# A change to a kernel

A Trainium2 kernel in Tile for eight cores. Each change is traced through the code before it is run; then its result is given, and at the end why.

## The inputs

From the reference program:

~~~python
D_MODEL = 1024
BATCH = 1
SEQ = 1024
DEPTH = 1
DEC_BATCH = 1
DEC_SEQ = 256
PAST_LEN = 128
D_MIX = D_MODEL
HEAD_DIM = 64
D_ATTN = D_MIX // 2
N_HEADS = D_ATTN // HEAD_DIM
N_KV_HEADS = 2
Q_PER_KV = N_HEADS // N_KV_HEADS
D_KV = N_KV_HEADS * HEAD_DIM
D_CONV = D_MIX - D_ATTN
CONV_WIDTH = 31
CONV_PAD = CONV_WIDTH // 2
D_IN = D_ATTN + 2 * D_KV + 2 * D_CONV
N_EXPERTS = 16
CAPACITY_FACTOR = 2
D_EXPERT = D_MODEL
GRID_W = 64
ROPE_THETA = 10000.0
ROPE_AXIS_DIM = HEAD_DIM // 2
Q_BLOCK = 128
EPS = 1e-6
kernel_name = "hybrid_conformer_axialgqa_ec_moe_encoder"
_drawn_inputs = setup_float32
def setup_float32(seed: int = 0) -> dict:
    key = jax.random.key(0)
    ks = jax.random.split(key, 24)
    f32 = jnp.float32
    nrm = lambda k, shape, sc: jax.random.normal(k, shape, f32) * sc
    D = D_MODEL
    return {
        "x_prompt": nrm(ks[0], (BATCH, SEQ, D), 1.0),
        "x_sample": nrm(ks[1], (DEC_BATCH, DEC_SEQ, D), 1.0),
        "c_prompt": nrm(ks[2], (BATCH, D), 1.0),
        "c_sample": nrm(ks[3], (DEC_BATCH, D), 1.0),
        "ada_w": nrm(ks[4], (DEPTH, D, 6 * D), 0.5 * D ** -0.5),
        "ada_b": nrm(ks[5], (DEPTH, 6 * D), 0.02),
        "norm_mix": 1.0 + nrm(ks[6], (DEPTH, D), 0.05),
        "w_in": nrm(ks[7], (DEPTH, D, D_IN), D ** -0.5),
        "q_norm": 1.0 + nrm(ks[8], (DEPTH, HEAD_DIM), 0.05),
        "k_norm": 1.0 + nrm(ks[9], (DEPTH, HEAD_DIM), 0.05),
        "conv_w": nrm(ks[10], (DEPTH, CONV_WIDTH, 1, D_CONV), CONV_WIDTH ** -0.5),
        "conv_b": nrm(ks[11], (DEPTH, D_CONV), 0.02),
        "conv_ln_g": 1.0 + nrm(ks[12], (DEPTH, D_CONV), 0.05),
        "conv_ln_b": nrm(ks[13], (DEPTH, D_CONV), 0.02),
        "w_out": nrm(ks[14], (DEPTH, D_MIX, D), D_MIX ** -0.5),
        "norm_ffn": 1.0 + nrm(ks[15], (DEPTH, D), 0.05),
        "w_router": nrm(ks[16], (DEPTH, D, N_EXPERTS), D ** -0.5),
        "w_gate": nrm(ks[17], (DEPTH, N_EXPERTS, D, D_EXPERT), D ** -0.5),
        "w_up": nrm(ks[18], (DEPTH, N_EXPERTS, D, D_EXPERT), D ** -0.5),
        "w_down": nrm(ks[19], (DEPTH, N_EXPERTS, D_EXPERT, D), D_EXPERT ** -0.5),
    }
def setup_float32(seed=0):
    import zlib
    import numpy as np
    out = dict(_drawn_inputs(seed))
    spreads = {}
    factors = {'ada_b': 3.94,
     'norm_mix': 6.786,
     'q_norm': 8.0,
     'k_norm': 8.0,
     'conv_b': 8.0,
     'conv_ln_g': 7.046,
     'conv_ln_b': 8.0,
     'norm_ffn': 5.212}
    for name, (base, spread) in spreads.items():
        noise = np.random.default_rng([zlib.crc32(name.encode()), seed]).standard_normal(out[name].shape)
        drawn = base * np.exp(spread * noise) if base else spread * noise
        out[name] = __import__('jax').numpy.asarray(drawn.astype(out[name].dtype))
    for name, factor in factors.items():
        out[name] = (out[name] * factor).astype(out[name].dtype)
    return out
def setup_inputs():
    return {k: jnp.asarray(v).astype(jnp.bfloat16) for k, v in setup_float32(0).items()}
~~~

## The kernel

This version passes the check below. Parts that the changes do not touch are left out, as marked.

~~~python
import numpy as np
from concourse import mybir
import concourse.bass as bass
from concourse.libnrt import PhysicalAddress, get_dma_mask_from_physical, logical_to_physical_core_id
from concourse.kernels.custom_comms.operand import DstId, remote_transfer
C8 = ("core_a", "core_b", "hbm")
BF, F32, F16, F32R, I32 = (mybir.dt.bfloat16, mybir.dt.float32, mybir.dt.float16,
                           mybir.dt.float32r, mybir.dt.int32)
A = mybir.AluOpType
AF = mybir.ActivationFunctionType
X = mybir.AxisListType.X
G8 = [list(range(8))]
# ... lines 13 to 38 left out
def _root_route(arm):
    rank = arm.logical % 8
    cores = [logical_to_physical_core_id(arm.logical - rank + r, arm.pa.node_id % 4, trn_type="TRN2") for r in range(8)]
    assert cores[rank] == arm.pa.phys
    masks = [[e for e in range(16) if get_dma_mask_from_physical(c, cores[0]) >> e & 1] for c in cores]
    root = PhysicalAddress.from_phys(cores[0])
    return rank, DstId(rid=root.rid, pnc=root.pnc), masks
def kernel(tc, ins, outs):
    nc = tc.nc
    V, S, T, P, SY = nc.vector, nc.scalar, nc.tensor, nc.gpsimd, nc.sync
# ... lines 49 to 67 left out
    def after(inst, on):
        tc.add_manual_dep(inst.ins, on.ins.name, SYNC, reason="stage the loads")
        return inst
    def exchange(*moves, turns=None):
        with tc.collective(replica_groups=G8, shared_outs=[m[0] for m in moves], sems=len(moves)) as cc:
            incs = [cc.remote_dma_broadcast_einops(o, i, remote_sem=s_, **{kind: pat})
                    for (o, i, kind, pat), s_ in zip(moves, cc.sems)]
            for m in turns or range(len(moves)):
                cc.wait_inc(cc.sems[m], incs[m], acquire=[moves[m][0]])
    A2A, AG = ("rearrange", "R p S f -> S p R f"), ("repeat", "R p f -> S p R f")
    with tc.sbuf_pool(name="wts", bufs=1) as wp, tc.sbuf_pool(name="per", bufs=1) as pp, \
            tc.tile_pool(name="dr", bufs=1, space=bass.MemoryType.DRAM) as dp, \
            tc.psum_pool(name="psa", bufs=1, reuse_waits="tile") as pa:
        wo = wp.tile([128, 8, 1024], BF, name="wo")
        wg = [wp.tile([128, 8, 1024], BF, name="wg0"), None]
        wu = [wp.tile([128, 8, 1024], BF, name="wu0"), None]
        wd = [None, None]
        xo = pp.tile([128, 1024], BF, name="xo")
# ... lines 86 to 88 left out
        identf = pp.tile([128, 128], F32, name="identf")
# ... lines 90 to 97 left out
        rows_p = [rows_pt[:, i] for i in range(4)]
        rows_s = [rows_st[:, i] for i in range(3)]
        mixT = pp.tile([128, 8, 160], F16, name="mixT")
        iota_s = pp.tile([128, 128], F16, name="iota_s")
        iota_a = pp.tile([128, 128], F16, name="iota_a")
        iota_t = pp.tile([128, 1024], F16, name="iota_t")
        eps = pp.tile([128, 1], F32, name="eps")
# ... lines 105 to 110 left out
        with tc.sbuf_pool(name="ph1", bufs=1) as q1:
            with tc.psum_pool(name="ps1", bufs=1, reuse_waits="tile") as psp:
# ... lines 113 to 142 left out
                SY.dma_start(out=ada1[:], in_=ins["ada_w"][0][:, 0:2048])
                SY.dma_start(out=xo[:], in_=ins["x_prompt"][0])
                SY.dma_start(out=xs[:], in_=ins["x_sample"][0])
                rows = q1.tile([74, 128], BF, name="rows")
                for a, n, nm in ((0, 8, "norm_mix"), (16, 48, "ada_b"), (8, 8, "norm_ffn"), (64, 4, "conv_ln_g"), (68, 4, "conv_ln_b")):
                    SY.dma_start(out=rows[a:a + n], in_=ins[nm][0].rearrange("(k p) -> k p", p=128))
                for i, nm in enumerate(("q_norm", "k_norm")):
                    SY.dma_start(out=rows[72 + i:73 + i].rearrange("p (h f) -> p h f", h=2),
# ... lines 151 to 153 left out
                SY.dma_start(out=wk[:], in_=wv[:, :, 512:768])
# ... lines 155 to 157 left out
                ada2 = wg[0][:, 0:4].rearrange("p a f -> p (a f)")
# ... lines 159 to 164 left out
                with tc.issue_after(idi.ins):
                    V.tensor_scalar(cl[:], rc[:], -40.0, None, op0=A.max)
                S.activation(cf[:], cl[:], AF.Exp, scale=-1.0)
                S.activation(cf[:], cf[:], AF.Ln, bias=1.0)
                sgi = S.activation(cf[:], cf[:], AF.Exp, scale=-1.0)
                V.tensor_tensor(sc[:], cf[:], rc[:], op=A.mult)
# ... lines 171 to 177 left out
                for c in range(0, 8, 4):
                    after(SY.dma_start(out=wq[:, c:c + 4], in_=wv[:, c:c + 4, 0:512]), modi)
                SY.dma_start(out=cst[:], in_=const_d[:, :])
                SY.dma_start(out=wrow[:], in_=ins["conv_w"][0].rearrange("w o c -> w (o c)"))
                SY.dma_start(out=rope[:], in_=rope_d[bass.ds(pid, 1), :, :, :].rearrange("o p a b -> p (o a) b"))
                for c in range(0, 8, 4):
                    SY.dma_start(out=wgt[:, c:c + 4], in_=wv[:, c:c + 4, 1280:1792])
                for c in range(0, 8, 4):
                    SY.dma_start(out=wvl[:, c:c + 4], in_=wv[:, c:c + 4, 768:1280])
                SY.dma_start(out=cbr[:], in_=bc(ins["conv_b"][0:1, :], [128, 64]))
                for c in range(2):
                    SY.dma_start(out=ada2[:, 2048 * c:2048 * c + 2048], in_=ins["ada_w"][0][:, 2048 + 2048 * c:4096 + 2048 * c])
                SY.dma_start(out=wr[:], in_=ins["w_router"][0].rearrange("(k p) e -> p k e", p=128))
                SY.dma_start(out=idxb[:], in_=idx_d[bass.ds(pid, 1), :, :].rearrange("o p c -> p (o c)"))
# ... lines 192 to 196 left out
                with tc.issue_after(sgi.ins):
                    S.activation(xn[:], xo[:], AF.Square, accum_out=ssq[:, 0:1])
                with tc.issue_after(modi.ins):
                    V.scalar_tensor_tensor(xns[:], xs[:], 1.0, xs[:], op0=A.mult, op1=A.mult, accum_out=ssq[0:32, 1:2])
                rsqrt(rst[:], rst[:], ssq[:], 1.0 / 1024)
                V.tensor_scalar(xn[:], xo[:], rst[:, 0:1], None, op0=A.mult)
                xni = V.tensor_scalar(xns[:], xs[:], rst[0:32, 1:2], None, op0=A.mult)
                pr_ = b1("prow", BF, 1024)
                T.transpose(pr_[:, 0:74], rows[:], identb[0:74, 0:74])
                with tc.issue_after(xni.ins):
# ... lines 207 to 211 left out
                for k in range(8):
                    T.transpose(pxv(k), xn[:, 128 * k:128 * k + 128], identf[:])
                for k in range(8):
                    pxi = T.transpose(pxs[:, 32 * k:32 * k + 32], xns[:, 128 * k:128 * k + 128], identf[0:32, 0:32])
                with tc.issue_after(pxi.ins):
# ... lines 217 to 219 left out
                P.tensor_copy(g2m[:], cst[:, 0:128])
                P.tensor_copy(hsr[:], cst[:, 128:256])
# ... lines 222 to 225 left out
                V.tensor_reduce(md1[:].rearrange("p a b -> p (a b)"), mall[:].rearrange("p r f -> p f r"), axis=X, op=A.add)
                V.tensor_tensor(md1[:], md1[:], bc(rcol[:, 16:32].unsqueeze(2), [128, 16, 2]), op=A.add)
                V.scalar_tensor_tensor(gs[:], md1[:, 8:16], 1.0, bc(rcol[:, 0:8].unsqueeze(2), [128, 8, 2]), op0=A.add, op1=A.mult)
# ... lines 229 to 231 left out
                for k in range(8):
                    if k < 4:
                        S.activation(hh[:, k, 0:128], pxv(k), AF.Identity, scale=gs[:, k, 0:1], bias=md1[:, k, 0:1])
                    else:
                        V.tensor_scalar(hh[:, k, 0:128], pxv(k), gs[:, k, 0:1], md1[:, k, 0:1], op0=A.mult, op1=A.add)
                pxs3 = pxs[:, 0:256].rearrange("p (k f) -> p k f", k=8)
                V.tensor_tensor(h32[:, :, 128:160], pxs3, bc(gs[:, :, 1:2], [128, 8, 32]), op=A.mult)
                V.tensor_tensor(h32[:, :, 128:160], h32[:, :, 128:160], bc(md1[:, 0:8, 1:2], [128, 8, 32]), op=A.add)
                V.tensor_copy(hh[:, :, 128:160], h32[:, :, 128:160])
                for k in range(8):
                    if k < 4:
                        V.tensor_scalar(h32[:, k, 0:128], pxv(k), gs[:, k, 0:1], md1[:, k, 0:1], op0=A.mult, op1=A.add)
                    else:
                        S.activation(h32[:, k, 0:128], pxv(k), AF.Identity, scale=gs[:, k, 0:1], bias=md1[:, k, 0:1])
                hli = V.tensor_tensor(hl[:, 0:4], h32[:, 0:4], hh[:, 0:4], op=A.subtract)
                V.tensor_tensor(hl[:, 4:8], h32[:, 4:8], hh[:, 4:8], op=A.subtract)
                def proj(dst, w, c0, part=2):
                    for k in range(8):
                        T.matmul(dst, lhsT=w[:, k, c0:c0 + 128], rhs=(hl if part == 1 else hh)[:, k],
# ... lines 251 to 255 left out
                RQ = q1.tile([128, 8, 2, 160], F32R, name="RQ")
                RQS = q1.tile([128, 2, 256], F32R, name="RQS")
                for t_ in (RQ[64:128].rearrange("p r a f -> p (r a f)"), RQS[64:128].rearrange("p a f -> p (a f)")):
                    P.memset(t_.bitcast(F32), 0.0)
                P.memset(RQ[64:65, :, 1].bitcast(F32), 1.0)
                P.memset(RQS[64:65, 1].bitcast(F32), 1.0)
                P.memset(wcol[:], 0.0)
                A2 = q1.tile([128, 1056 + 288], F16, name="A2")
                P.memset(A2[:], 0.0)
# ... lines 265 to 272 left out
                def project(i):
                    n, w, offs, gcol = parts[i]
                    for j, c0 in enumerate(offs):
                        for h in range(2):
                            proj(pz[i][:, 160 * j:160 * j + 160], w, c0, h)
                    V.tensor_scalar(fl(zq[i], n), pz[i][:, 0:160 * n], rcol[:, gcol:gcol + 1], None, op0=A.mult)
                    S.activation(fl(sq[i], n), pz[i][:, 0:160 * n], AF.Square)
                def rotate(i):
# ... lines 281 to 287 left out
                    V.tensor_tensor(t1[i][:, 0:n], zq[i][:, 0:n].bitcast(F32), bc(C_, [128, n, 160]), op=A.mult)
                    V.tensor_tensor(t2[i][:, 0:n], psw[:, 0:m].rearrange("p (b f) -> p b f", b=n), bc(S_, [128, n, 160]), op=A.mult)
                    V.tensor_tensor(t2[i][:, 0:n], t2[i][:, 0:n], t1[i][:, 0:n], op=A.add)
                    if i == 0:
                        V.tensor_tensor(t1[0][:, 0], t2[0][:, 0], rs[0][:, 0], op=A.mult)
                        for g in range(2):
                            P.tensor_copy(sqk[:, 4 * g:4 * g + 4, 1], bc(t1[0][64 * g:64 * g + 64, 0:1], [64, 4, 160]))
                    else:
                        for par in range(2):
                            hp = slice(64 * par, 64 * par + 64)
                            d0 = 4 * (i - 1) + par
                            qki_ = V.tensor_tensor(sqk[:, d0:d0 + 3:2, 0], t2[i][hp], rs[i][hp], op=A.mult)
# ... lines 300 to 302 left out
                with tc.issue_after(hli.ins):
                    V.tensor_copy(wcol[0:64], pw[0:64, 0:31:2])
                V.tensor_copy(wcol[64:128, 0:15], pw[0:64, 1:31:2])
                P.tensor_tensor(Wd[:], bc(cst[:, 384:448].unsqueeze(1), [128, 16, 64]), bc(wcol[:].unsqueeze(2), [128, 16, 64]), op=A.mult)
# ... lines 307 to 314 left out
                exchange((RQ[0:64].rearrange("p r a f -> p r (a f)"), sqk[:].rearrange("p r a f -> p r (a f)"), *A2A))
# ... lines 316 to 318 left out
                for i in range(2):
# ... lines 320 to 323 left out
                    S.activation(gci, gci, AF.Exp, scale=-1.0)
                    S.activation(gci, gci, AF.Ln, bias=1.0)
                    S.activation(gci, gci, AF.Exp, scale=-1.0)
                for i in range(2):
                    for j in range(2):
                        proj(pvl[i][:, 160 * j:160 * j + 160], wvl, 256 * i + 128 * j)
                    for par in range(2):
                        hp = slice(64 * par, 64 * par + 64)
                        V.tensor_tensor(sa[:, 4 * i + par:4 * i + par + 3:2], pvl[i][hp, 0:320].rearrange("p (b f) -> p b f", b=2),
                                        gc[hp, 2 * i:2 * i + 2], op=A.mult)
                vc = q1.tile([128, 1, 160], F16, name="vc")
                vai = S.copy(vc[:, 0], pv[:, 0:160])
                for g in range(2):
                    P.tensor_copy(sv[:, 4 * g:4 * g + 4], bc(vc[64 * g:64 * g + 64], [64, 4, 160]))
# ... lines 338 to 345 left out
                last = {}
                def seq(eng, fn, *a, **k):
                    if eng in last:
                        with tc.issue_after(last[eng].ins):
                            i_ = fn(*a, **k)
                    else:
                        i_ = fn(*a, **k)
                    last[eng] = i_
                    return i_
                Mt, Ot, Ct, fb = b1("Mt"), b1("Ot"), b1("Ct"), b1("fb")
# ... lines 356 to 366 left out
                P.memset(vaug[:, :, 64:65], 1.0)
                mv = q1.tile([128, 2, 2], F32, name="mv")
                P.memset(mv[:], 1.0)
                def score(t, c=0):
                    pS = b1("pS")
                    if t < 8:
                        seq("T", T.matmul, pS[:], lhsT=RQ[:, t, 0, 0:128], rhs=RQ[:, 4 * c:4 * c + 4, 1, 0:128], start=True, stop=True)
                        seq("V", V.tensor_reduce, mxh[:, t, c:c + 1], pS[:], axis=X, op=A.max)
                        if t % 2 and c:
                            seq("V", V.tensor_tensor, mx[:, t - 1:t + 1], mxh[:, t - 1:t + 1, 0], mxh[:, t - 1:t + 1, 1], op=A.max)
                    else:
                        seq("T", T.matmul, pS[:, 0:256], lhsT=RQS[:, 0, 128 * (t - 8):128 * (t - 8) + 128], rhs=RQS[:, 1], start=True, stop=True)
                        seq("V", V.tensor_reduce, mx[:, t:t + 1], pS[:, 0:256], axis=X, op=A.max)
                def maxrow(t0):
                    bk = Mt if t0 < 8 else Ct
# ... lines 382 to 388 stand in the diff
                def keys(t0, kt):
                    pr_t = t0 < 8
                    qs = RQ[:, t0:t0 + 2, 0, 0:128] if pr_t else RQS[:, 0]
                    pT_ = b1("pT")
                    for i in range(2):
                        kk = RQ[:, kt + i, 1, 0:128] if pr_t else RQS[:, 1, 128 * i:128 * i + 128]
                        seq("T", T.matmul, pT_[:, 256 * i:256 * i + 256], lhsT=kk, rhs=qs, start=True, stop=True)
                    pe = q1.tile([128, 2, 256], F16, name="pe", tag="pe", bufs=8)
                    pes[t0].append((kt, pe))
                    seq("S", S.activation, pe[:].rearrange("p a b -> p (a b)"), pT_[:], AF.Exp, scale=0.125)
# ... lines 399 to 406 stand in the diff
                                seq("T", T.matmul, pO[:, 65 * j:65 * j + 65], lhsT=pe[:, i, 128 * j:128 * j + 128],
                                    rhs=vaug[:, kt + i + (0 if pr_t else 8)], start=(kt + i == 0), stop=(kt + i == nk - 1))
                    rc_ = q1.tile([128, 2, 1], F32, name="rc_", tag="rc_", bufs=2)
                    ov = pO.rearrange("p (a f) -> p a f", a=2)
                    seq("V", V.reciprocal, rc_[:], ov[:, :, 64:65])
                    if pr_t:
                        return seq("V", V.tensor_tensor, mixa[:, t0:t0 + 2], ov[:, :, 0:64], bc(rc_[:], [128, 2, 64]), op=A.mult)
                    for s in range(4):
                        ps_ = slice(32 * s, 32 * s + 32)
                        r = seq("V", V.tensor_tensor, smixa[:, s::4], ov[ps_, :, 0:64], bc(rc_[ps_], [32, 2, 64]), op=A.mult)
                    return r
                def conv_steps():
                    for t in range(10):
                        dst = Ct[:, 64 * t:64 * t + 64] if t < 8 else fb[:, 64 * t - 512:64 * t - 448]
                        o = 128 * t if t < 8 else 1056 + 128 * (t - 8)
                        for i in range(16):
                            yield seq("T", T.matmul, dst, lhsT=A2[:, o + 2 * i:o + 2 * i + 128], rhs=Wd[:, i], start=(i == 0), stop=(i == 15))
                cgen = conv_steps()
                def conv(n):
                    for _ in range(n):
                        next(cgen)
                def vtrans():
# ... lines 429 to 431 left out
                    return seq("S", S.copy, vaug[:, :, 0:64], pvt[:, 0:640].rearrange("p (t f) -> p t f", t=10))
                for a in range(2):
                    P.tensor_copy(RQS[0:64, a].rearrange("p (r f) -> p r f", r=8), RQ[0:64, :, a, 128:160])
# ... lines 435 to 437 left out
                P.tensor_copy(vsm[:].rearrange("p (r f) -> p r f", r=8), RV[:, :, 128:160])
                pvt = Ot[:, 0:320].bitcast(F16)
                P.tensor_copy(A2[64:128, 14:1038], A2[0:64, 15:1039])
                P.tensor_copy(A2[64:128, 1070:1326], A2[0:64, 1071:1327])
                def stage(wt, src, c0, c1, on):
                    for i_ in wload(wt, src, c0, c1):
                        after(i_, on)
# ... lines 445 to 447 left out
                def modulation_rows():
                    seq("V", V.tensor_reduce, md[:].rearrange("p a b -> p (a b)"), mall2[:].rearrange("p r f -> p f r"), axis=X, op=A.add)
                    seq("V", V.tensor_tensor, md[:], md[:], bc(rcol[:, 32:64].unsqueeze(2), [128, 32, 2]), op=A.add)
                    seq("V", V.scalar_tensor_tensor, vec7[:, 1::4].rearrange("p s k -> p k s"), md[:, 16:24], 1.0,
                        bc(rcol[:, 8:16].unsqueeze(2), [128, 8, 2]), op0=A.add, op1=A.mult)
                    P.tensor_copy(vec7[:, 0::4].rearrange("p s k -> p k s"), md[:, 0:8])
                    P.tensor_copy(vec7[:, 2::4].rearrange("p s k -> p k s"), md[:, 8:16])
                    P.tensor_copy(vec7[:, 3], md[:, 24:32, 0])
                def modulation_bcast():
                    prw = Mt[0:56, 0:64].bitcast(F16)
                    seq("T", T.transpose, prw, vec7[:].rearrange("p a b -> p (a b)"), identh[:])
                    seq("S", S.copy, rowT[:], prw)
                    SY.dma_start(out=rd[:], in_=rowT[:])
                def rows_bcast(on):
                    for i in range(3):
                        after(SY.dma_start(out=rows_pt[:, i], in_=bc(rd[8 * i:8 * i + 8].rearrange("a b -> (a b)").unsqueeze(0), [128, 1024])), on)
                    for g in range(4):
                        SY.dma_start(out=rows_st[32 * g:32 * g + 32],
                                     in_=bc(rd[32:56].rearrange("(i g c) b -> g i (c b)", i=3, g=4)[g].unsqueeze(0), [32, 3, 256]))
                    SY.dma_start(out=rows_pt[:, 3], in_=bc(rd[24:32].rearrange("a b -> (a b)").unsqueeze(0), [128, 1024]))
# ... lines 468 to 477 left out
                def ln_scale():
                    seq("S", S.activation, rl[:], mv[:, :, 1], AF.Ln, bias=eps[:])
                    seq("S", S.activation, rl[:], rl[:], AF.Exp, scale=-0.5)
                def fill(n):
                    for _ in range(n):
                        seq("T", T.matmul, fb[:], lhsT=zz[:, 0:128], rhs=zz[:], start=True, stop=True)
                def ln_norm():
# ... lines 485 to 490 stand in the diff
                        for i in range(2):
                            c = 2 * h + i
                            seq("T", T.transpose, pyv[:, i, 0:128], yn[:, 128 * c:128 * c + 128], identh[:])
                            seq("T", T.transpose, pyv[:, i, 128:160], yns[:, 128 * c:128 * c + 128], identh[0:32, 0:32])
                        for i in range(2):
                            c = 2 * h + i
                            seq("V", V.tensor_scalar, yf[:, c], pyv[:, i], rcol[:, 64 + c:65 + c], rcol[:, 68 + c:69 + c], op0=A.mult, op1=A.add)
                        yh = ye_[:, 2 * h:2 * h + 2]
                        seq("V", V.tensor_scalar, yh, yf[:, 2 * h:2 * h + 2], -40.0, None, op0=A.max)
                        seq("S", S.activation, yh, yh, AF.Exp, scale=-1.0)
                        seq("S", S.activation, yh, yh, AF.Ln, bias=1.0)
                        seq("S", S.activation, yh, yh, AF.Exp, scale=-1.0)
# ... lines 503 to 516 stand in the diff
                conv(32), score(4, 1), keys(2, 0), score(5, 0)
                modulation_rows()
                conv(32), score(5, 1), keys(2, 2), values(0), score(6, 0)
                modulation_bcast()
                conv(32), score(6, 1), keys(2, 4), maxrow(4)
                conv(32), keys(2, 6), score(7, 0), score(8), score(9)
                seq("V", V.tensor_tensor, mixc[:], Ct[:].rearrange("p (a b) -> p a b", a=8), bc(cbr[:].unsqueeze(1), [128, 8, 64]), op=A.add)
                conv(32), keys(4, 0), score(7, 1), keys(4, 2)
                for s in range(4):
                    ps_ = slice(32 * s, 32 * s + 32)
                    smc = seq("V", V.tensor_tensor, smixc[:, s::4], fb[ps_, 0:128].rearrange("p (a f) -> p a f", a=2),
                              bc(cbr[ps_].unsqueeze(1), [32, 2, 64]), op=A.add)
                rows_bcast(smc)
                exchange((Rc[:], mixc[:], *A2A), (Rsc[:], smixc[:], *A2A))
                maxrow(8), keys(4, 4), maxrow(6), keys(4, 6)
                values(2)
                keys(8, 0), keys(6, 0), keys(6, 2)
                values(4)
                keys(6, 4), keys(6, 6)
                ln_stats(0)
                values(8)
# ... lines 538 to 545 stand in the diff
                for g in range(4):
                    P.tensor_copy(xos[32 * g:32 * g + 32], xs[:, 256 * g:256 * g + 256])
                po_ = [b1(f"po{c}") for c in range(2)]
                pos = b1("pos")
                def project_out(ss, c):
                    for s in ss:
                        seq("T", T.matmul, po_[c][:], lhsT=mixT[:, s, 0:128], rhs=wo[:, s, 512 * c:512 * c + 512], start=(s == 0), stop=(s == 7))
                def project_samples(ss):
                    for s in ss:
                        for g in range(4):
                            seq("T", T.matmul, pos[32 * g:32 * g + 32, 0:256], lhsT=mixT[:, s, 128:160], rhs=wo[:, s, 256 * g:256 * g + 256],
                                start=(s == 0), stop=(s == 7), tile_position=(0, 32 * g))
                pav = Ot[:, 0:320].bitcast(F16).rearrange("p (c f) -> p c f", c=4)
                for c in range(4):
                    seq("T", T.transpose, pav[:, c, 0:128], Ra[:].rearrange("p a b -> p (a b)")[:, 128 * c:128 * c + 128], identh[:])
# ... lines 561 to 574 stand in the diff
            def ps1(nm, dt=F32, n=512):
# ... lines 576 to 581 stand in the diff
            x1s = q2.tile([128, 256], F32, name="x1s")
            s2 = q2.tile([128, 4], F32, name="s2")
            s2p = q2.tile([128, 1], F32, name="s2p")
            jks = jk[:, 0:256]
            r2 = q2.tile([128, 2], F32, name="r2")
# ... lines 587 to 592 left out
            h2Ts = q2.tile([128, 8, 128], F16, name="h2Ts")
            P.memset(h2Ts[:], 0.0)
            seq("V", V.tensor_tensor, x1s[:], pos[:, 0:256], rows_s[0][:], op=A.mult)
            seq("V", V.tensor_tensor, x1s[:], x1s[:], xos[:], op=A.add)
# ... lines 597 to 616 stand in the diff
                seq("V", V.scalar_tensor_tensor, h2o[:, hc], ht[:, hc], r2[:, 0:1], rows_p[2][:, hc], op0=A.mult, op1=A.add)
            phs = ps1("phs", F16, 1024)
            for b in range(2):
                seq("T", T.transpose, phs[:, 128 * b:128 * b + 128], h2so[:, 128 * b:128 * b + 128], identh[:])
            seq("S", S.copy, h2Ts[:].rearrange("p (g b) t -> p b g t", b=2)[:, :, :, 0:32],
                phs[:, 0:256].rearrange("p (b g t) -> p b g t", b=2, g=4))
            for c in (0, 1):
                ph = ps1("ph", F16, 1024)
# ... lines 625 to 627 left out
                    seq("V", V.tensor_copy, h2T[:, 4:8].rearrange("p a b -> p (a b)"), ph[:, 0:512])
                else:
                    seq("S", S.copy, h2T[:, 0:4].rearrange("p a b -> p (a b)"), ph[:, 0:512])
            seq("S", S.copy, x1h[:].rearrange("p a b -> p (a b)"), x1)
            pl = ps1("pl")
            for k in range(8):
                seq("T", T.matmul, pl[:, 16:32], lhsT=h2Ts[:, k], rhs=wr[:, k], start=(k == 0), stop=(k == 7))
# ... lines 635 to 641 stand in the diff
            dum = q2.tile([128, 1], F32, name="dum")
            sm = q2.tile([128, 2], F32, name="sm")
            kx = q2.tile([128, 8, 4], F32, name="kx")
            lv = pl[:, 0:32].rearrange("p (i e) -> p i e", i=2)
            V.tensor_reduce(mm[:], lv, axis=X, op=A.max, negate=True)
            for i in range(2):
                ai = S.activation(af[:, i], lv[:, i], AF.Exp, bias=mm[:, i:i + 1], accum_out=sm[:, i:i + 1])
            with tc.issue_after(ai.ins):
                S.activation(dum[:], eps[:], AF.Silu)
            V.reciprocal(sm[:], sm[:])
            V.tensor_tensor(af[:], af[:], bc(sm[:].unsqueeze(2), [128, 2, 16]), op=A.mult)
# ... lines 653 to 657 left out
            ks = q2.tile([32, 8, 4], F32, name="ks")
# ... lines 659 to 663 left out
            exchange((h2a[:, :, 0:512], h2o[:, 0:512], *AG), (kr[:], kx[:], *A2A), (ks[:], kx[0:32], *A2A),
                     (h2a[:, :, 512:1024], h2o[:, 512:1024], *AG), (sd[:], h2so[:], "repeat", "R p f -> S R p f"), turns=(1, 2, 0, 3, 4))
            for g in range(4):
                with tc.issue_after(kxi.ins):
                    V.tensor_copy(x1n[:, 2 * g:2 * g + 2].rearrange("p a b -> p (a b)"), x1s[32 * g:32 * g + 32])
            kcs = q2.tile([128, 2, 2], F32, name="kcs")
            h2s = q2.tile([128, 2, 1024], F16, name="h2s")
# ... lines 671 to 677 stand in the diff
            rkv = [q2.tile([128, 8], F32, name=f"rkv{e}") for e in range(2)]
            ohs = q2.tile([128, 2, 2, 32], F16, name="ohs")
            gis = q2.tile([128, 2, 2, 2], F16, name="gis")
            rks = q2.tile([128, 2, 2], F32, name="rks")
            V.memset(rks[:], 0.0)
            xe = q2.tile([128, 2, 8, 160], F16, name="xe")
            sl_own = q2.tile([128, 2, 2], F32, name="sl_own")
            sls_own = q2.tile([32, 2, 2], F32, name="sls_own")
            krow = q2.tile([128, 2, 1024], F32, name="krow", tag="krow", bufs=1)
# ... lines 687 to 699 stand in the diff
            wd[1] = q2.tile([128, 8, 1024], BF, name="wd1")
            pks = ps1("pks")
            for e in range(2):
                for s in range(8):
                    T.transpose(pks[:, 256 * e + 32 * s:256 * e + 32 * s + 32], bc(ks[:, s, 2 + e:3 + e], [32, 128]), identf[0:32, 0:32])
            def compare(e, s):
                if s in ON_ACT[e]:
                    return S.activation(ja[:], krow[:, e], AF.Sign, scale=-1.0, bias=kr[:, s, e:e + 1], accum_out=rka[e][:, s:s + 1])
# ... lines 708 to 714 stand in the diff
                        prev = f_(*a_)
                    else:
                        with tc.issue_after(prev.ins):
                            prev = f_(*a_)
                return prev
            def gather(e):
                if e == 0:
                    b2_ = ps2("pxe0")
                    bk = [b2_[:, 0:512], b2_[:, 512:1024]] + [ps1("pxe")[:] for _ in range(2)]
                else:
                    b2_ = [ps2("pxe2") for _ in range(2)]
                    bk = [b2_[i // 2][:, 512 * (i % 2):512 * (i % 2) + 512] for i in range(4)]
                pv2 = [b_[:, 0:320].rearrange("p (a c) -> p a c", a=2) for b_ in bk]
                gm, lv_ = wm, lv
                for n, s in enumerate(order):
                    for k in range(8):
                      with tc.issue_after(gm.ins):
                        gm = T.matmul(pv2[k // 2][:, k % 2, 0:128], lhsT=h2a[:, s, 128 * k:128 * k + 128], rhs=oh[:, e, s],
# ... lines 733 to 738 left out
                for k2 in range(4):
                    cp = (S.copy if k2 % 2 else V.tensor_copy)
                    if e == 0 and k2 % 2:
                        with tc.issue_after(la.ins):
                            r.append(cp(xe[:, e, 2 * k2:2 * k2 + 2], pv2[k2]))
                    elif e == 0:
                        with tc.issue_after(lv_.ins):
                            r.append(cp(xe[:, e, 2 * k2:2 * k2 + 2], pv2[k2]))
                    else:
# ... lines 748 to 772 stand in the diff
                                          accum_out=rks[:, e, h:h + 1])
                    with tc.issue_after(lp.ins):
                        lp = P.tensor_scalar(ohs[:, e, h], iota_a[:, 0:32], 768.0, rks[:, e, h:h + 1], op0=A.subtract, op1=A.is_equal)
                return la, lp
            la, lp = sample_ranks(0, la, lp)
            with tc.issue_after(la.ins):
                la = S.copy(krow[:, 1], pk1[:])
            ca, cv = gather(0)
            la, lv = ca, cv
            def slots():
                for e in range(2):
                    V.tensor_copy(gi[:, e, :, 0], kr[:, :, e])
                    V.tensor_copy(gi[:, e, :, 1], tokc[:])
                    V.tensor_copy(gis[:, e, :, 0], kcs[:, :, e])
                    V.tensor_copy(gis[:, e, :, 1], tokc[:, 0:2])
                    pg = ps1("pg")
                    for s in range(8):
                        T.matmul(pg[:, 0:2], lhsT=oh[:, e, s], rhs=gi[:, e, s], start=(s == 0), stop=(s == 7))
# ... lines 791 to 794 left out
                stage(wd[1], ins["w_down"][0, 1], 0, 8, si)
# ... lines 796 to 800 left out
            def gate_up(e, hm=None, la=la, lp=lp):
                for f in range(8):
                    pgu = ps1("pgu")
                    for k in range(8):
                        T.matmul(pgu[:, 0:160], lhsT=wg[e][:, k, 128 * f:128 * f + 128], rhs=xe[:, e, k], start=(k == 0), stop=(k == 7))
                    for k in range(8):
                        m = T.matmul(pgu[:, 160:320], lhsT=wu[e][:, k, 128 * f:128 * f + 128], rhs=xe[:, e, k], start=(k == 0), stop=(k == 7))
                    sg = q2.tile([128, 160], F32, name="sg", tag="sg", bufs=2)
                    if e == 0 and f == 0:
                        hm = lv
                    with tc.issue_after(la.ins):
                        la = sgi2 = S.activation(sg[:], pgu[:, 0:160], AF.Silu)
                    with tc.issue_after(hm.ins):
                        hm = V.tensor_tensor(hid[e][:, f], pgu[:, 160:320], sg[:], op=A.mult)
                    if e == 0 and f < 4:
                        la = chain(la, [(compare, (1, 2 * f + 1))])
                        hm = chain(hm, [(compare, (1, 2 * f))])
                        lp = chain(lp, [(onehot, (1, 2 * f)), (onehot, (1, 2 * f + 1))])
                    if e == 0 and f == 4:
                        la, lp = sample_ranks(1, la, lp)
                    for _ in range(3 if e else 0):
                        hm = scatter(hm)
                return m, hm
            def down(e):
                pyd = ps2("pyd")
                for c in range(2):
# ... lines 827 to 829 left out
                    V.tensor_tensor(ys[e][:, 4 * c:4 * c + 4, 0:128], pyd[:, 512 * c:512 * c + 512].rearrange("p (r d) -> p r d", r=4),
                                    rows_p[3][:, 512 * c:512 * c + 512].rearrange("p (r d) -> p r d", r=4), op=A.mult)
                pys = ps1("pys")
# ... lines 833 to 836 left out
                V.tensor_tensor(ys[e][:, :, 128:160], pys[:, 0:256].rearrange("p (k c) -> p k c", k=8),
                                bc(g2s[:].unsqueeze(2), [128, 8, 32]), op=A.mult)
# ... lines 839 to 843 left out
            with tc.issue_after(gm.ins):
# ... lines 845 to 849 left out
            SY.dma_start(out=sls[:], in_=sls_d[:].rearrange("(h r) t x -> (r t) h x", h=2))
            Gh = [wg[0], wu[0]]
# ... lines 852 to 855 left out
            def scatter(prev=None):
                if not todo:
                    return prev
                with tc.issue_after(prev.ins):
                    return scatter1()
            def scatter1():
                p2, h, e = todo.pop(0)
                if e >= 16:
                    return V.tensor_scalar(Gs[:, p2, h], iota_t[:, 0:256], sls[:, h, 2 * p2 + 1:2 * p2 + 2], sls[:, h, 2 * p2:2 * p2 + 1],
                                           op0=A.is_equal, op1=A.mult)
                return V.tensor_scalar(Gv[h][:, e], iota_t[:, 512 * h:512 * h + 512], slv[:, e, 1:2], slv[:, e, 0:1],
                                       op0=A.is_equal, op1=A.mult)
            for _ in range(8):
                hm = scatter(hm)
            with tc.issue_after(hm.ins):
# ... lines 871 to 877 left out
            osl = q2.tile([128, 10, 128], BF, name="osl")
            sel4 = q2.tile([32, 4, 128], F16, name="sel4")
            P.memset(sel4[:], 0.0)
            for j in range(4):
                P.tensor_copy(sel4[:, j, 32 * j:32 * j + 32], identh[0:32, 0:32])
            oall = q2.tile([128, 10, 8, 128], BF, name="oall", tag="h2a", bufs=1)
            pf = [ps1(f"pf{i}") for i in range(4)]
            pfs = ps2("pfs")
            ysT = q2.tile([128, 2, 2, 128], F16, name="ysT")
            def sample_rows(e):
# ... lines 888 to 892 left out
                S.copy(ysT[:, e].rearrange("p a b -> p (a b)"), pyt[:, 0:256])
# ... lines 894 to 905 left out
            with tc.issue_after(dm.ins):
# ... lines 907 to 911 left out
            def finish_pair(i):
                V.tensor_tensor(osl[:, 2 * i:2 * i + 2], pf[i][:, 0:256].rearrange("p (a b) -> p a b", a=2), x1r[:, 2 * i:2 * i + 2], op=A.add)
            def pair(prev, i, e):
                with tc.issue_after(prev.ins):
                    m = prompt_sum(e, 2 * i)
                with tc.issue_after(m.ins):
                    return prompt_sum(e, 2 * i + 1)
            m = pair(pair(m0, 0, 0), 1, 0)
            with tc.issue_after(m.ins):
# ... lines 921 to 924 left out
            with tc.issue_after(m.ins):
                m = sample_rows(1)
            for i in range(2, 4):
                m = pair(pair(m, i, 0), i, 1)
                finish_pair(i)
                if i == 2:
# ... lines 931 to 951 stand in the diff
~~~

## The check

Each version is built for the chip and then run in the instruction-level simulator with its race detector on. The run must end, and the outputs must be finite and agree with the reference within bounds. A version can fail by a data race, a semaphore race, a deadlock, NaN or inf, wrong values, a read of memory that it has not written, or a refusal by the build. The simulator fills memory that was never written with NaN and refuses most reads of bytes that still belong to an earlier tile. Tile gives a tile its slot at its first write; tiles of one tag take their slots in the order in which the code first writes them, while other ready work may be reordered; a deadlock over slots is found when the kernel is built.

## Change 1, to the kernel above

~~~diff
--- before.py
+++ after.py
@@ -382,7 +382,7 @@
                     for j in range(2):
                         seq("T", T.transpose, bk[0:1, 256 + 128 * j:384 + 128 * j], mx[:, t0 + j:t0 + j + 1], identf[:])
                     if t0 < 8:
-                        seq("S", S.mul, RQ[64:65, t0:t0 + 2, 0, 0:128], bk[0:1, 256:512].rearrange("p (a b) -> p a b", a=2), -1.0)
+                        return seq("S", S.mul, RQ[64:65, t0:t0 + 2, 0, 0:128], bk[0:1, 256:512].rearrange("p (a b) -> p a b", a=2), -1.0)
                     else:
                         seq("S", S.mul, RQS[64:65, 0], bk[0:1, 256:512], -1.0)
                 pes = {t: [] for t in range(0, 10, 2)}
@@ -399,8 +399,7 @@
                 def values(t0):
                     pr_t = t0 < 8
                     nk = 8 if pr_t else 2
-                    slot = 130 * (t0 // 2 % 2) if t0 < 8 else 260
-                    pO = Ot[:, slot:slot + 130]
+                    pO = Ot[:, 130 * (t0 // 2 % 2):130 * (t0 // 2 % 2) + 130] if t0 < 8 else fb[:, 256:386]
                     for j in range(2):
                         for kt, pe in pes[t0]:
                             for i in range(2):
@@ -485,6 +484,7 @@
                     for i, (n, r_, y_) in enumerate(((128, Rc, yn), (32, Rsc, yns))):
                         seq("V", V.tensor_scalar, y_[:], r_[:].rearrange("p a b -> p (a b)"), mv[0:n, i, 0:1], rl[0:n, i:i + 1],
                             op0=A.subtract, op1=A.mult)
+                    return last["V"]
                 def ln_affine():
                     for h, bk in ((0, Ct), (1, Mt)):
                         pyv = bk[:, 0:160].bitcast(F16).rearrange("p (c f) -> p c f", c=2)
@@ -503,14 +503,14 @@
                 def ln_silu(h):
                     seq("V", V.tensor_tensor, mixT[:, 4 + 2 * h:6 + 2 * h], yf[:, 2 * h:2 * h + 2], ye_[:, 2 * h:2 * h + 2], op=A.mult)
                 score(0, 0), score(0, 1), score(1, 0), score(1, 1), score(2, 0), score(2, 1)
-                maxrow(0)
+                ready = maxrow(0)
+                stage(wo, ins["w_out"][0], 0, 8, ready)
+                stage(wg[0], ins["w_gate"][0, 0], 0, 8, ready)
                 score(3, 0)
                 keys(0, 0), keys(0, 2)
                 score(3, 1)
                 keys(0, 4)
                 vcp = vtrans()
-                stage(wo, ins["w_out"][0], 0, 8, vcp)
-                stage(wg[0], ins["w_gate"][0, 0], 0, 4, vcp)
                 score(4, 0)
                 keys(0, 6)
                 maxrow(2)
@@ -538,8 +538,8 @@
                 values(6)
                 ln_stats(1)
                 ln_scale()
-                fill(4)
-                ln_norm()
+                fill(5)
+                yni = ln_norm()
                 exchange((Ra[:], mixa[:], *A2A), (Rsa[:], smixa[:], *A2A))
                 ln_affine()
                 fill(2)
@@ -561,14 +561,14 @@
                     seq("T", T.transpose, pav[:, c, 128:160], Rsa[:].rearrange("p a b -> p (a b)")[:, 128 * c:128 * c + 128], identh[0:32, 0:32])
                 wcp = seq("V", V.tensor_copy, mixT[:, 0:4], pav)
                 ln_silu(0), ln_silu(1)
+                fill(2)
                 project_samples(range(4))
                 for c in range(2):
                     project_out(range(4), c)
                 project_samples(range(4, 8))
                 for c in range(2):
                     project_out(range(4, 8), c)
-                stage(wg[0], ins["w_gate"][0, 0], 4, 8, wcp)
-                stage(wu[0], ins["w_up"][0, 0], 0, 6, wcp)
+                stage(wu[0], ins["w_up"][0, 0], 0, 8, yni)
         with tc.sbuf_pool(name="ph2", bufs=1, reuse_waits="tile") as q2, tc.psum_pool(name="ps3", bufs=1, reuse_waits="tile") as psp:
             def ps2(nm):
                 return psp.tile([128, 1024], F32, name=nm, tag="b2", bufs=2)
@@ -576,6 +576,7 @@
                 return pa.tile([128, n], dt, name=nm, tag="b1", bufs=4)
             for nm, w_ in (("w_gate", wg), ("w_up", wu)):
                 w_[1] = q2.tile([128, 8, 1024], BF, name=nm + "1")
+            stage(wg[1], ins["w_gate"][0, 1], 0, 4, yni)
             xh = q2.tile([128, 2, 1024], F32, name="xh", tag="krow", bufs=1)
             x1, ht = xh[:, 0], xh[:, 1]
             jk = q2.tile([128, 1024], BF, name="jk", tag="ja", bufs=1)
@@ -597,20 +598,22 @@
             seq("S", S.activation, jks, x1s[:], AF.Square, accum_out=s2p[:])
             pss = ps1("pss")
             seq("T", T.matmul, pss[:, 0:1], lhsT=cst[:, 256:384], rhs=s2p[:], start=True, stop=True)
-            def rsqrt2(i, src):
-                seq("S", S.activation, r2[:, i:i + 1], src, AF.Ln, scale=1.0 / 1024, bias=eps[:])
+            def rsqrt2(i, src, bias):
+                seq("S", S.activation, r2[:, i:i + 1], src, AF.Ln, scale=1.0 / 1024, bias=bias)
                 seq("S", S.activation, r2[:, i:i + 1], r2[:, i:i + 1], AF.Exp, scale=-0.5)
-            for c in range(2):
-                hc = slice(512 * c, 512 * c + 512)
-                seq("V", V.tensor_tensor, x1[:, hc], po_[c][:], rows_p[0][:, hc], op=A.mult)
-                seq("V", V.tensor_tensor, x1[:, hc], x1[:, hc], xo[:, hc], op=A.add)
-                seq("S", S.activation, jk[:, hc], x1[:, hc], AF.Square, accum_out=s2[:, c:c + 1])
-                if c == 0:
-                    rsqrt2(1, pss[:, 0:1])
-                P.tensor_tensor(ht[:, hc], x1[:, hc], rows_p[1][:, hc], op=A.mult)
+            h0, h1 = slice(0, 512), slice(512, 1024)
+            seq("V", V.tensor_tensor, x1[:, h0], po_[0][:], rows_p[0][:, h0], op=A.mult)
+            P.tensor_tensor(x1[:, h0], x1[:, h0], xo[:, h0], op=A.add)
+            seq("V", V.tensor_tensor, x1[:, h1], po_[1][:], rows_p[0][:, h1], op=A.mult)
+            seq("V", V.tensor_tensor, x1[:, h1], x1[:, h1], xo[:, h1], op=A.add)
+            rsqrt2(1, pss[:, 0:1], eps[:])
+            seq("S", S.activation, jk[:, h0], x1[:, h0], AF.Square, accum_out=s2[:, 0:1])
+            seq("S", S.activation, s2[:, 3:4], s2[:, 0:1], AF.Identity, scale=1.0 / 1024, bias=eps[:])
+            seq("S", S.activation, jk[:, h1], x1[:, h1], AF.Square, accum_out=s2[:, 1:2])
+            rsqrt2(0, s2[:, 1:2], s2[:, 3:4])
+            seq("V", V.tensor_tensor, ht[:, h0], x1[:, h0], rows_p[1][:, h0], op=A.mult)
+            P.tensor_tensor(ht[:, h1], x1[:, h1], rows_p[1][:, h1], op=A.mult)
             seq("V", V.scalar_tensor_tensor, hts[:], x1s[:], r2[:, 1:2], rows_s[1][:], op0=A.mult, op1=A.mult)
-            seq("V", V.tensor_tensor, s2[:, 3:4], s2[:, 0:1], s2[:, 1:2], op=A.add)
-            rsqrt2(0, s2[:, 3:4])
             seq("V", V.tensor_tensor, h2so[:], hts[:], rows_s[2][:], op=A.add)
             for c in range(2):
                 hc = slice(512 * c, 512 * c + 512)
@@ -635,7 +638,7 @@
             for k in range(8):
                 seq("T", T.matmul, pl[:, 0:16], lhsT=h2T[:, k], rhs=wr[:, k], start=(k == 0), stop=(k == 7))
             fb2 = ps1("fb2")
-            for _ in range(12):
+            for _ in range(10):
                 seq("T", T.matmul, fb2[:], lhsT=zz[:, 0:128], rhs=zz[:], start=True, stop=True)
             af = q2.tile([128, 2, 16], F32, name="af")
             mm = q2.tile([128, 2], F32, name="mm")
@@ -671,7 +674,6 @@
             for s in range(8):
                 SY.dma_start(out=h2s[32 * (s % 4):32 * (s % 4) + 32, s // 4].rearrange("t (g f) -> t g f", g=4),
                              in_=sd[s].rearrange("(g t) f -> t g f", g=4))
-            krs = q2.tile([1, 512], F32, name="krs")
             oh = q2.tile([128, 2, 8, 128], F16, name="oh")
             gi = q2.tile([128, 2, 8, 2], F16, name="gi")
             rka = [q2.tile([128, 8], F32, name=f"rka{e}") for e in range(2)]
@@ -687,13 +689,15 @@
             jv = q2.tile([128, 1024], mybir.dt.uint8, name="jv")
             ja = q2.tile([128, 1024], BF, name="ja", tag="ja", bufs=1)
             ON_ACT = ((1, 3, 5, 7), (1, 3, 5, 7))
-            order = (0, 1, 2, 3, 5, 4, 7, 6)
+            order = (0, 1, 2, 3, 4, 5, 6, 7)
             pk0 = [ps1(f"pk0{i}") for i in range(2)]
             pk1 = ps2("pk1")
             for s in range(8):
                 T.transpose(pk0[s // 4][:, 128 * (s % 4):128 * (s % 4) + 128], bc(kr[:, s, 0:1], [128, 128]), identf[:])
             for s in range(8):
                 krc = T.transpose(pk1[:, 128 * s:128 * s + 128], bc(kr[:, s, 1:2], [128, 128]), identf[:])
+            for j in range(4):
+                V.tensor_copy(kcs[32 * j:32 * j + 32], ks[:, j::4, 2:4])
             la = S.copy(krow[:, 0, 0:512], pk0[0][:])
             V.tensor_copy(krow[:, 0, 512:1024], pk0[1][:])
             wd[0] = wo
@@ -708,7 +712,7 @@
                 return V.tensor_scalar(jv[:], krow[:, e], kr[:, s, e:e + 1], 0.0, op0=A.is_gt, op1=A.add, accum_out=rkv[e][:, s:s + 1])
             def onehot(e, s):
                 on_a = s in ON_ACT[e]
-                return (V if e == 0 and s < 2 else P).tensor_scalar(oh[:, e, s], (iota_a if on_a else iota_s)[:], (rka if on_a else rkv)[e][:, s:s + 1], None, op0=A.is_equal)
+                return (V if e == 0 and s not in (3, 5) else P).tensor_scalar(oh[:, e, s], (iota_a if on_a else iota_s)[:], (rka if on_a else rkv)[e][:, s:s + 1], None, op0=A.is_equal)
             def chain(prev, steps):
                 for f_, a_ in steps:
                     if prev is None:
@@ -748,25 +752,15 @@
                         r.append(cp(xe[:, e, 2 * k2:2 * k2 + 2], pv2[k2]))
                 return r[3], r[2]
             la = chain(la, [(compare, (0, s)) for s in (1, 3)])
-            with tc.issue_after(la.ins):
-                la = S.copy(krs[:], pks[0:1])
-            lv = chain(None, [(compare, (0, 0)), (onehot, (0, 0)), (onehot, (0, 1)), (compare, (0, 2)), (compare, (0, 4)), (compare, (0, 6))])
+            lv = chain(None, [(compare, (0, 0)), (onehot, (0, 0)), (onehot, (0, 1)), (compare, (0, 2)), (onehot, (0, 2)), (compare, (0, 4)),
+                              (onehot, (0, 4)), (compare, (0, 6)), (onehot, (0, 6)), (onehot, (0, 7))])
             la = chain(la, [(compare, (0, s)) for s in (5, 7)])
-            lp = chain(None, [(onehot, (0, s)) for s in order[2:]])
+            lp = chain(None, [(onehot, (0, s)) for s in (3, 5)])
             wm = warm(ps1("wp_"), 3)
-            stage(wu[0], ins["w_up"][0, 0], 6, 8, wm)
-            stage(wg[1], ins["w_gate"][0, 1], 0, 8, wm)
             stage(wd[0], ins["w_down"][0, 0], 0, 8, wm)
+            stage(wg[1], ins["w_gate"][0, 1], 4, 8, wm)
             stage(wu[1], ins["w_up"][0, 1], 0, 8, wm)
             def sample_ranks(e, la, lp):
-                if not e:
-                    pkc = ps1("pkc")
-                    for e_ in range(2):
-                        for h in range(2):
-                            with tc.issue_after(wm.ins):
-                                T.transpose(pkc[:, 2 * h + e_:2 * h + e_ + 1], krs[0:1, 256 * e_ + 128 * h:256 * e_ + 128 * h + 128], identf[0:1, 0:1])
-                    with tc.issue_after(la.ins):
-                        la = S.copy(kcs[:].rearrange("p a b -> p (a b)"), pkc[:, 0:4])
                 for h in range(2):
                     with tc.issue_after(la.ins):
                         la = S.activation(ja[:, 0:256], pks[:, 256 * e:256 * e + 256], AF.Sign, scale=-1.0, bias=kcs[:, h, e:e + 1],
@@ -931,21 +925,22 @@
                     with tc.issue_after(m.ins):
                         m = sample_sum(1)
             V.tensor_copy(osl[:, 8:10], pfs[:, 0:256].rearrange("p (a b) -> p a b", a=2))
+            pieces = ((0, 2), (2, 2), (4, 2), (8, 2), (6, 2))
             o0 = outs[0].rearrange("b (t p) d -> p (b t) d", p=128)
             o1 = outs[1].rearrange("b (t p) d -> p (b t) d", p=128)
-            with tc.collective(replica_groups=G8, shared_outs=[oall[:]], sems=5) as cc:
+            with tc.collective(replica_groups=G8, shared_outs=[oall[:]], sems=len(pieces)) as cc:
                 for arm in tc.SwitchCoreId([mybir.EngineType.Pool], n=512):
                     rank, dst, masks = _root_route(arm)
                     eng = masks[rank]
-                    for i in range(5):
+                    for i, (t, n) in enumerate(pieces):
                         cc.remote_dma_fused([
-                            remote_transfer(dst_ids=[dst], dma_engine_mask=sum(1 << e for e in eng[j::2]), remote_sem=cc.sems[i].sem,
-                                            src=osl[:, 2 * i + j], dst=oall[:, 2 * i + j, rank])
-                            for j in range(2)])
+                            remote_transfer(dst_ids=[dst], dma_engine_mask=sum(1 << e for e in eng[j::n]), remote_sem=cc.sems[i].sem,
+                                            src=osl[:, t + j], dst=oall[:, t + j, rank])
+                            for j in range(n)])
                     if rank == 0:
-                        for i in range(5):
-                            cc.wait_inc(cc.sems[i], sum(len(m) for m in masks), acquire=[oall[:, 2 * i:2 * i + 2]])
+                        for i, (t, n) in enumerate(pieces):
+                            cc.wait_inc(cc.sems[i], sum(len(m) for m in masks), acquire=[oall[:, t:t + n]])
             with tc.If(pid == 0):
-                for i in range(5):
-                    (S if i % 2 else SY).dma_start(out=o0[:, 2 * i:2 * i + 2] if i < 4 else o1,
-                                                   in_=oall[:, 2 * i:2 * i + 2].rearrange("p t a b -> p t (a b)"))
+                for i, (t, n) in enumerate(pieces):
+                    (S if i % 2 else SY).dma_start(out=o0[:, t:t + n] if t < 8 else o1,
+                                                   in_=oall[:, t:t + n].rearrange("p t a b -> p t (a b)"))
~~~

### Trace

1. Hunks in order.
 - `maxrow` returns its `S.mul` for t0 < 8.
 - `values(8)` moves from Ot columns 260:390 to `fb[:, 256:386]`.
 - `ln_norm` returns `last["V"]`.
 - `stage(wo)` and `stage(wg[0])`, now 0..8, move up to `ready`.
 - `fill(5)` replaces `fill(4)`, and `yni` is named.
 - A `fill(2)` precedes `project_samples`; `wu[0]` 0..8 is staged on `yni`.
 - `wg[1]` 0..4 is staged at the start of ph2.
 - The x1/ht/rsqrt2 block is rewritten (s2 columns 0, 1, 3; Pool takes two ops).
 - There are 10 warm matmuls instead of 12.
 - `krs` is gone and `pkc` is gone; `kcs` is filled from `ks`.
 - `order` is now natural; one-hots move from Pool to Vector for e=0.
 - The output pieces are reordered.

2. `values(8)` in fb. Conv writes fb only for t=8,9: `64*t-512` gives 0:64 and 64:128. The generator yields 10*16=160 steps, and the printed calls are five times `conv(32)`, so all 160 come before the `smc` reads. Are two groups open in fb when a `start` clears the bank's bits? For t0=8, nk=2 and `pes[8]` holds one entry, kt=0. With j=0, i=0 starts and i=1 stops on 256:321; then j=1 does the same on 321:386. The groups are sequential and conv's sums were complete. A clear removes bits and not data, as the Trainium skill's PSUM page says, so the `smc` data would survive even with late reads. 386 columns fit in 512.

3. Who overwrites fb next? `fill` writes `fb[:]` whole. It is called after `values(8)`, `values(6)`, `ln_stats(1)` and `ln_scale()`. The reads `ov[:, :, 64:65]` and `ov[ps_, :, 0:64]` are accesses of the same tile, recorded before the fill, so the matmul waits for them. The operands are Vector reads of PSUM into SBUF with one PSUM input each, which is legal.

4. The added `fill(2)` extends fb's life past the `pav` transposes. Could pos or po_ need fb's bank and wait for ever? `fill` goes through `seq("T", ...)` and precedes `project_samples(range(4))` in that chain, so fb's last access is issued before the first write of pos. fb already owns its slot and the fill waits for no new tile. There is no cycle.

5. Staging on `ready`. `maxrow(0)` has t0=0 < 8, so it returns an instruction and `ready.ins` exists. `wg[0][:, 0:4]` holds `ada2`. Is ada2 read, in code order, after the new place? Between the new and old places stand `score(3, ...)`, `keys(0, ...)` and `vtrans()`; the printed ones touch RQ, pS, mxh, mx, pT_, pe, vaug and pvt. Three lines of vtrans are left out; its printed end copies pvt to vaug. Earlier readers of ada2 are the same tile's accesses and hold the DMA back. For `wg[0][:, 4:8]` the stretch is longer, to the end of project_out. The printed functions in it read RQ, RQS, A2, Wd, mixa, Ct, fb, yn, mixT, wo and others, none of them wg[0]. Left-out lines (468-477, for example) could hold an alias; nothing printed does.

6. `wo` is read by `project_out` and `project_samples`, both after its stage. `wu[0]` is staged whole at the place where 0..6 stood, now on `yni`, an earlier Vector instruction; the last chunks no longer come later on `wm`. `yni` is `last["V"]`, set two lines earlier by the `tensor_scalar` loop, so it is never missing.

7. `wg[1]` halves: 0..4 on `yni` directly after its tile call, 4..8 on `wm`. Together they are chunks 0..7. `gate_up(1)` reads `wg[1][:, k]` later in code. The early DMA may wait for ph1 tiles whose space it takes; every reader of those is earlier code, and the queue's later DMAs (`h2s`) are not needed by those readers. `wd[0]` is wo and its load comes after the projection reads. No circle appears.

8. Rewritten norm. `x1[:, h0]` is the Vector product from po_[0] (PSUM), then a Pool add with `xo`, both in SBUF: legal, since Pool never sees PSUM. `x1[:, h1]` is all Vector. S queue: rsqrt2(1) with eps; Square h0 into s2 column 0; Identity writes column 3 as s2_0/1024+eps; Square h1 into column 1; Ln computes s2_1/1024 + column 3, then Exp(-0.5x). That equals rsqrt((s2_0+s2_1)/1024+eps). Every column is written before its read, and same-engine waits are Tile's. The bias is a [128,1] F32 operand. `ht` h0 on Vector and h1 on Pool read finished x1 halves and cover 0:1024 before the `h2o` loop. `hts` reads `r2[:, 1:2]`, written first.

9. `kcs` from `ks`. Old: kcs[p,h,e] = krs[256e+128h+p], where column 256e+32s+q of pks is ks[q,s,2+e]. So p=32j+q gives s=4h+j. New: `kcs[32 * j:32 * j + 32]` from `ks[:, j::4, 2:4]`, shape [32,2,2]. For j=0, s is 0,4; for j=3, s is 3,7. The index agrees. Coverage is 4*32=128 partitions, each starting on a quadrant. Values are the same F32, and `kr` is compared with its own transposes in the same way. `ks` is acquired inside `exchange` (turn 2) before this copy. No remaining printed line reads `krs` or `pkc`, and one fewer b1 tile only eases slots.

10. One-hots. V chain: compare 0, onehot 0, onehot 1, compare 2, onehot 2, compare 4, onehot 4, compare 6, onehot 6, onehot 7. Onehots 1 and 7 read `rka[0]` columns from S compares 1 and 7; the S chain is copy, 1, 3, 5, 7, and needs from V only the krow half copied earlier. Pool does 3 and 5, also from S. So oh[:,0,0..7] is filled: V has 0,1,2,4,6,7 and P has 3,5. For e=1 all stay on Pool. Does the natural `order` wait on itself? Tensor takes s=0..7, and no one-hot needs gather. `lv` is still a Vector instruction and `lp` a Pool one, so `issue_after` binds the right engines. The sum over s does not depend on order beyond rounding; the flags of the matmul are in left-out lines, driven by the same enumerate.

11. Output pieces. (0,2),(2,2),(4,2),(8,2),(6,2) cover 0..9 once. Semaphore i belongs to piece i both in the send and in `wait_inc`; with n=2, `eng[j::2]` still sums to len(eng), so the total over masks is unchanged. Piece i=3 has t=8 and goes to o1, [128,2,1024]; piece i=4 goes to o0[:, 6:8]. The acquire slices match the DMA slices. `osl[:, 8:10]` is copied before the collective, and 6:8 by finish_pair(3).

12. Weighing: no fault was met. The riskiest new access is the full overwrite of `wg[0]` at `ready`, closed over the printed code because for `wg[0][:, 0:4]` only scores, keys and vtrans lie between, and for `wg[0][:, 4:8]` none of the printed functions in the longer stretch reads wg[0], with the left-out lines as residue. Next is `values(8)` in fb, closed by the 160 conv steps and the later `fill(5)`. The forecast is that the version will pass.

Verdict before the run: it passes the check (chance of passing: 86 in 100).

### Result

The version read memory that it had not written, or went out of bounds.

~~~text
concourse.bass_interp.WorkerFailure: Worker process crashed during simulation: 1 (exit code 1), 2 (exit code 1), 3 (exit code 1), 4 (exit code 1), 5 (exit code 1), 6 (exit code 1), 7 (exit code 1), 8 (exit code 1)
Worker 1 raised RuntimeError: Attempt to read data for sbuf tensor rka0_1349 (id: 156) accessed memory that's potentially conflicting with
- RQS_314 (line 257, id: 63)
(The other workers' errors are in this exception's `raised`, and on stderr.)
~~~

## Trying a fix

The message says that a read of `rka0` met bytes still belonging to `RQS`, to which its line 257 and id 63 refer. `rka[0]` is written by column: `compare(0, s)` writes column s for s in `ON_ACT[0]`. The change put `(onehot, (0, 7))` into the Vector chain, but `compare(0, 7)` stands in the following `la = chain(...)` for `(5, 7)`. Tile therefore sees the read of column 7 before any write to it and has no write for it to wait for. Issue order on Scalar supplies no wait on Vector. The repair must put that compare earlier in code. Joining 5 and 7 to the chain of 1 and 3 keeps Scalar's order and the new one-hot split. One-hots 1, 3 and 5, and the printed ones for e=1, already follow their compares.

~~~diff
--- before.py
+++ after.py
@@ -752,8 +752,7 @@
                         r.append(cp(xe[:, e, 2 * k2:2 * k2 + 2], pv2[k2]))
                 return r[3], r[2]
-            la = chain(la, [(compare, (0, s)) for s in (1, 3)])
+            la = chain(la, [(compare, (0, s)) for s in (1, 3, 5, 7)])
             lv = chain(None, [(compare, (0, 0)), (onehot, (0, 0)), (onehot, (0, 1)), (compare, (0, 2)), (onehot, (0, 2)), (compare, (0, 4)),
                               (onehot, (0, 4)), (compare, (0, 6)), (onehot, (0, 6)), (onehot, (0, 7))])
-            la = chain(la, [(compare, (0, s)) for s in (5, 7)])
             lp = chain(None, [(onehot, (0, s)) for s in (3, 5)])
             wm = warm(ps1("wp_"), 3)
~~~

All four `rka[0]` columns now have their writes ahead of every one-hot in code, so `onehot(0, 7)` waits for `compare(0, 7)`. Scalar still runs 1, 3, 5, 7 and needs from Vector only the earlier `krow` half, so no circle arises, and no tile or byte is added. The remaining risk is a fault after this read, such as in `kcs`, the early weight loads or the reordered output pieces; the printed lines show none. Chance of passing: 88 in 100.

The patched version passed the check.

The run confirms that tracing `compare(0, 7)` ahead of the Vector chain closes the read, and with it the version passes; it was not run on a chip. This cures the fault: the one-hot now waits for the write of its column. Scalar's order 1, 3, 5, 7 and the new split of the one-hots stay, so nothing of the change is given up. The word "must" in the reasoning for the fix was too strong: moving the one-hot of s=7 to a place after the compares of 5 and 7 would also put the write first in code. The other hunks passed together, and no run tested one alone.

## Why change 1 failed

The rule is the tracing model's: Tile records dependencies in the order in which the code writes the accesses, so a read written before its writer does not wait for it. Before the change, `lp = chain(None, [(onehot, (0, s)) for s in order[2:]])` stood after both `la` chains, and it held the one-hot of s=7.

A chip would be harmed too. The code gives the one-hot no wait on the compare, and since Tile also tracks a write after a read, the compare, traced later, would be held behind the one-hot. The one-hot would then be built from whatever bytes the column held before; this was not run.

The trace in hindsight. Step 10 went wrong. It said "Onehots 1 and 7 read `rka[0]` columns from S compares 1 and 7; the S chain is copy, 1, 3, 5, 7", taking the engine's chain as a whole and assuming that Tile orders the read after the compare wherever each is written. Asking for each `rka[0]` column which earlier line writes it would have answered 1 yes, 7 no.

Step 12's "no fault was met" is therefore false, and it ranked the wrong access as riskiest. Step 5 had applied to `wg[0]` the very test of code order that step 10 omitted. The trace named no second fault, and the patched version showed none.

To carry over. When one-hots or other consumers move between engine chains in Tile, go down the code in written order and check for every column that its writer is traced before the read; a writer on a later line, on whatever engine, gives the read nothing to wait for.
